# A change to a kernel

A Trainium2 kernel in raw Bass. Each change is traced through the code before it is run; then its result is given, and at the end why.

## The inputs

From the reference program:

~~~python
D_MODEL = 1024
BATCH = 1
SEQ = 256
DEPTH = 1
GRID_W = 64
CTX_LEN = 256
RET_HEADS = 4
RET_DK = 128
RET_DV = 128
RET_CHUNK = 128
WIN_HEADS = 8
WIN_KV_HEADS = 2
WIN_HEAD_DIM = 64
WINDOW = 128
WIN_BLOCK = 128
NA_HEADS = 8
NA_HEAD_DIM = 64
NA_ROWS_MAX = 8
NA_COLS = 16
N_EXPERTS = 16
EXPERT_HIDDEN = 1024
CAPACITY_FACTOR = 2
N_BRANCHES = 3
N_MOD = 6
ROPE_BASE = 10000.0
EPS = 1e-6
NEG_INF = -1e30
RET_QK = RET_HEADS * RET_DK
RET_V = RET_HEADS * RET_DV
WIN_Q = WIN_HEADS * WIN_HEAD_DIM
WIN_KV = WIN_KV_HEADS * WIN_HEAD_DIM
NA_W = NA_HEADS * NA_HEAD_DIM
IN_SPLITS = (('q_r', RET_QK), ('k_r', RET_QK), ('v_r', RET_V), ('g_r', RET_V),
             ('q_w', WIN_Q), ('k_w', WIN_KV), ('v_w', WIN_KV),
             ('q_n', NA_W), ('k_n', NA_W), ('v_n', NA_W),
             ('gates', N_BRANCHES * D_MODEL))
IN_COLS = 2 * RET_QK + 2 * RET_V + WIN_Q + 2 * WIN_KV + 3 * NA_W + N_BRANCHES * D_MODEL
KV_NAMES = ('k_r', 'v_r', 'k_w', 'v_w', 'k_n', 'v_n')
def setup_inputs(seed=0):
    out = dict(first_inputs(seed))
    for name, value in second_inputs(seed + 1).items():
        if name != "x":
            out[name + "_2"] = value
    return out
def setup_inputs(seed=0):
    import zlib
    import numpy as np
    out = dict(_drawn_inputs(seed))
    spreads = {}
    factors = {'b_mod': 3.349,
     'g_mix': 8.0,
     'g_ffn': 7.318,
     'ret_gn': 8.0,
     'win_sink': 8.0,
     'na_rpb': 8.0,
     'nsa_cmp_pos_2': 5.109,
     'nsa_q_gain_2': 8.0,
     'nsa_k_gain_2': 8.0,
     'rg_conv_b_2': 3.7,
     'rg_b_a_2': 64.0,
     'rg_b_x_2': 24.299}
    for name, (base, spread) in spreads.items():
        noise = np.random.default_rng([zlib.crc32(name.encode()), seed]).standard_normal(out[name].shape)
        drawn = base * np.exp(spread * noise) if base else spread * noise
        out[name] = __import__('jax').numpy.asarray(drawn.astype(out[name].dtype))
    for name, factor in factors.items():
        out[name] = (out[name] * factor).astype(out[name].dtype)
    return out
~~~

## The kernel

This version passes the check below. Parts that the changes do not touch are left out, as marked.

~~~python
from contextlib import ExitStack
# ... lines 2 to 7 stand in the diff
AX = mybir.AxisListType.X
P = 128
D = 1024
T = 256
KT = D // P
# ... lines 13 to 16 left out
EXPERTS, CAP = 16, 32
R_HEADS = 4
FFN_T = 22
RNN_T = 11
N_CMP = 15
# ... lines 22 to 27 stand in the diff
DECAY = {}
def lay(table, items):
    at = 0
# ... lines 31 to 43 left out
def plan_steps():
# ... lines 45 to 107 left out
    s += [("sum_sq", 6), ("apply", 6)]
    s += [("ffn_in", 1, i) for i in range(FFN_T)] + [("ffn_out", 1, j) for j in range(FFN_T // 2)]
    s += [("ffn_add", 1)]
# ... lines 111 to 117 stand in the diff
    one = {"mod", "kr", "qr", "vr", "gr", "kvw", "qw", "kn", "vn", "qn", "gate", "branch", "mix_out", "nkv", "nv",
           "cmp", "nsa_out", "ffn_in", "ffn_out", "rnn_in", "rnn_out"}
# ... lines 120 to 130 left out
    return keys
CHUNKS = chunk_keys()
# ... lines 133 to 146 stand in the diff
    jobs, last, emptied = {}, {}, {"act": 0, "dve": 0}
    turn = [0]
    def add(name, engine, bank=None, counted=True):
# ... lines 150 to 157 left out
        j.before = last.get(bank)
# ... lines 159 to 219 left out
def build(nc, w, small, out):
# ... lines 221 to 228 left out
    with ctx:
        def sb(name, shape, dt=F32):
# ... lines 231 to 240 stand in the diff
        silu_c = sb("silu_c", [P, 48])
        mod = sb("mod", [P, 48, 2])
        mod2 = sb("mod2", [P, 96])
        mod_a = sb("mod_a", [P, 7, 8])
# ... lines 245 to 251 stand in the diff
            return consts[0:rows, CONSTS[name][0]:CONSTS[name][0] + CONSTS[name][1]]
        def room(at, *shape, rows=P):
            size = 1
            for k in shape:
                size *= k
            v = arena[0:rows, at:at + size]
            if len(shape) == 2:
                v = v.rearrange("p (a b) -> p a b", a=shape[0])
            if len(shape) == 3:
                v = v.rearrange("p (a b c) -> p a b c", a=shape[0], b=shape[1])
            return v
# ... lines 263 to 287 left out
        hot_g = room(13408, 2, 512)
        x_cur, silu_g, hid, hid_t = room(14432, KT, CAP), room(14688, 512), room(15200, 512), room(15712, 4, 2 * CAP)
        qk = room(0, 3104)
# ... lines 291 to 297 stand in the diff
        n_p = room(10640, 3, 512)
        n_pt = [room(12176 + 1024 * i, 2, 2, T) for i in range(2)]
        cmp_p = room(14224, 2, 16, 15)
        cmp_pt = [room(14704 + 256 * i, T, rows=15) for i in range(2)]
# ... lines 302 to 309 stand in the diff
        bank = [ctx.enter_context(nc.psum_tensor(f"bank{i}", [P, 512], F32)) for i in range(8)]
        mods = bank[7]
        def mod_rows(b):
            return gates[:, 20:22, :].rearrange("p a b -> p (a b)") if b == 0 else norm_t[:, b % 2, :]
        landed = [sem(f"landed{i}") for i in range(SLOTS)]
        chunk_used = sem("chunk_used")
        job_done = sem("job_done")
# ... lines 317 to 322 stand in the diff
        sq_ready, std_ready, h_scaled, h_ready = sem("sq_ready"), sem("std_ready"), sem("h_scaled"), sem("h_ready")
        x_final = sem("x_final")
        sp_arg, sp_exp, sp_ready = sem("sp_arg"), sem("sp_exp"), sem("sp_ready")
        decay_arg, decay_exp, decay_ready = sem("decay_arg"), sem("decay_exp"), sem("decay_ready")
        roped = sem("roped")
        ret_sq_ready, ret_std, ret_ready = sem("ret_sq_ready"), sem("ret_std"), sem("ret_ready")
        max_ready, sink_ready, probs_ready = sem("max_ready"), sem("sink_ready"), sem("probs_ready")
        merged_ready = sem("merged_ready")
        aff_max, aff_ready, spread_ready = sem("aff_max"), sem("aff_ready"), sem("spread_ready")
        x_cur_ready, gate_up_done, silu_g_ready = sem("x_cur_ready"), sem("gate_up_done"), sem("silu_g_ready")
        hid_ready, hid_turned, hid_t_ready = sem("hid_ready"), sem("hid_turned"), sem("hid_t_ready")
        down_done, ye_taken, hot_g_ready = sem("down_done"), sem("ye_taken"), sem("hot_g_ready")
        flat_ready, n_sq_ready, n_std, n_normed = sem("flat_ready"), sem("n_sq_ready"), sem("n_std"), sem("n_normed")
        cmp_arg, cmp_exp, cmp_ready = sem("cmp_arg"), sem("cmp_exp"), sem("cmp_ready")
        n_max, n_ready = sem("n_max"), sem("n_ready")
        ffn_silu, conv_ready, rnn_tanh, rnn_sqrt_in, rnn_sqrt, rnn_ready = (
            sem("ffn_silu"), sem("conv_ready"), sem("rnn_tanh"), sem("rnn_sqrt_in"), sem("rnn_sqrt"),
            sem("rnn_ready"))
        out_landed = sem("out_landed")
# ... lines 342 to 348 left out
        X_JOBS = {1: [("mix_out", c) for c in range(4)], 2: [("combine", p) for p in range(4)],
                  4: [("nsa_out", c) for c in range(4)], 5: [("ffn_add", 0, p) for p in range(4)],
                  6: [("rnn_add", p) for p in range(4)]}
        NORM_GAIN = {0: ("g_mix", 0), 1: ("g_ffn", 0), 3: ("norm1", 0), 4: ("norm2", 0), 5: ("norm1", 8),
# ... lines 353 to 358 stand in the diff
            if ni == 1:
                return mod[:, 24 + k, 0:1]
            return mod2[:, SHIFT2[ni] + k:SHIFT2[ni] + k + 1]
        block = ctx.enter_context(nc.Block())
        @block.sync
        def _(sp_eng):
            eng = sp_eng
            rounds_a = FIRST_EXPERT // SLOTS_A
            first = w[0:rounds_a * SLOTS_A].rearrange("(r s) p f -> r s p f", s=SLOTS_A)
            for s in range(SLOTS_A):
                eng.dma_start(ring[:, s, :], first[0, s]).then_inc(landed[s], 16)
            with eng.Fori(1, rounds_a) as r:
                for s in range(SLOTS_A):
                    eng.wait_ge(chunk_used, r * SLOTS_A + (s + 1 - SLOTS_A))
                    eng.dma_start(ring[:, s, :], first[r, s]).then_inc(landed[s], 16)
            for c in range(rounds_a * SLOTS_A, FIRST_EXPERT):
                eng.wait_ge(chunk_used, c - SLOTS_A + 1)
                eng.dma_start(ring[:, slot_of(c), :], w[c]).then_inc(landed[slot_of(c)], 16)
            experts = w[FIRST_EXPERT:FIRST_SECOND].rearrange("(e s) p f -> e s p f", s=SLOTS)
            for s in range(SLOTS):
                if s < SLOTS_A:
                    eng.wait_ge(chunk_used, max(c for c in range(FIRST_EXPERT) if c % SLOTS_A == s) + 1)
                elif s == SLOTS_A:
                    eng.wait_ge(merged_ready, 4)
                eng.dma_start(ring[:, s, :], experts[0, s]).then_inc(landed[s], 16)
            with eng.Fori(1, EXPERTS) as e:
                for s in range(SLOTS):
# ... lines 386 to 399 stand in the diff
                eng.dma_start(out[:, 2 * p:2 * p + 2, :], X[:, 2 * p:2 * p + 2, :]).then_inc(out_landed, 16)
            eng.wait_ge(out_landed, 64)
        @block.gpsimd
        def _(eng):
            nc.gpsimd.memset(silu_c[:, 24:48], 0.0).then_inc(silu_ready, 1)
            eng.dma_start(cols[:, :], small["cols"]).then_inc(cols_landed, 16)
            eng.dma_start(consts[:, :], small["consts"]).then_inc(consts_landed, 16)
            eng.dma_start(decay_in, small["decay"]).then_inc(decay_landed, 16)
            eng.dma_start(wide[:, :, :], small["wide"]).then_inc(wide_landed, 16)
            eng.wait_ge(emptied["dve"], JOBS[("ret_s", 3, 1)].emptied)
            eng.dma_start(bias_n.rearrange("p h k q -> p (h k q)"), small["bias"]).then_inc(bias_landed, 16)
            eng.wait_ge(bias_landed, 16)
            eng.wait_ge(consts_landed, 16)
# ... lines 413 to 415 left out
            eng.wait_ge(emptied["dve"], JOBS[("combine", 3)].emptied)
            eng.dma_start(w2c, small["w2c"]).then_inc(w2_landed, 16)
        @block.tensor
        def _(pe):
            owed = [0]
            def mm(o, lhsT, rhs, start, stop, ends=None, grouped=False):
                i = nc.tensor.matmul(o, lhsT, rhs, start=start, stop=stop, skip_group_check=grouped)
                return settle(i, ends)
# ... lines 424 to 426 left out
            def settle(i, ends):
                if ends is not None:
                    i.then_inc(ends, 1)
                elif owed[0]:
                    i.then_inc(chunk_used, owed[0])
                    owed[0] = 0
                return i
            def chunk(key):
                c = CHUNK_NO[key]
                pe.wait_ge(landed[slot_of(c)], 16 * landed_count(c))
                return ring[:, slot_of(c), :].rearrange("p (k n) -> p k n", k=8)
            def begin(name):
                j = JOBS[name]
                if j.before is not None:
                    pe.wait_ge(emptied[j.before.engine], j.before.emptied)
# ... lines 442 to 449 stand in the diff
                for j in range(2):
                    for k in range(KT):
                        mm(b[:, j * n:(j + 1) * n], ck[:, k, j * P:(j + 1) * P], act(k), k == 0, k == KT - 1,
                           job_done if j == 1 and k == KT - 1 else None)
                owed[0] += 1
            def hx(k):
# ... lines 456 to 458 left out
            def key_tiles(x):
                ck = chunk(x)
# ... lines 461 to 466 left out
            def value_tiles(x, names, tokens):
                ck = chunk(x)
                for i, name in enumerate(names):
                    b = begin(name)
                    for j in range(2):
                        t = 2 * i + j
                        for k in range(KT):
                            mm(b[:, j * T:(j + 1) * T], H[:, k, t * P:(t + 1) * P], ck[:, k, :], k == 0, k == KT - 1,
                               job_done if j == 1 and k == KT - 1 else None)
                owed[0] += 1
            def step_sum_sq(ni):
# ... lines 478 to 489 left out
            def step_mod(blk, k):
                ck = ring[:, slot_of(CHUNK_NO[("mod", blk, k)]), :]
# ... lines 492 to 504 left out
            def step_mod_out(blk):
# ... lines 506 to 509 left out
            def step_kr(c):
                if c == 0:
                    h_is(0)
                key_tiles(("kr", c))
# ... lines 514 to 531 left out
            def step_kvw():
                ck = chunk(("kvw",))
# ... lines 534 to 591 left out
            def step_branch(ch, br):
                ck = chunk(("branch", ch, br)).rearrange("p k n -> p (k n)").rearrange("p (k n) -> p k n", k=4)
# ... lines 594 to 643 left out
            def step_experts():
# ... lines 645 to 650 left out
                before = [landed_count(FIRST_EXPERT + s) - 1 for s in range(SLOTS)]
                mm = nc.tensor.matmul
                with pe.Fori(0, EXPERTS // 4) as i:
                    for u in range(4):
# ... lines 655 to 662 left out
                        pe.sem_inc(chunk_used, 1)
# ... lines 664 to 669 left out
                        for c in range(4):
                            s = KT + c
                            pe.wait_ge(landed[s], i * 64 + 16 * (before[s] + u + 1))
                            ck = ring[:, s, :].rearrange("p (k n) -> p k n", k=2)
                            for kk in range(2):
                                k = 2 * c + kk
                                for j in range(4):
# ... lines 677 to 679 left out
                                    if kk == 0 and j == 3 and c:
                                        last.then_inc(chunk_used, 1)
                        last.then_inc(down_done, 1)
                        pe.wait_ge(down_done, i * 4 + (u + 1))
                        pe.sem_inc(chunk_used, 1)
                pe.wait_ge(ye_taken, EXPERTS + 1)
            def step_combine(p):
# ... lines 687 to 689 left out
                for i in range(2):
                    n = 2 * p + i
                    for j in range(4):
# ... lines 693 to 712 stand in the diff
                if part == 0:
                    pe.wait_ge(flat_ready, kv + 1)
                    cmp_bank[0] = begin(("cmp", kv))
# ... lines 716 to 722 left out
            def step_cmp_k():
# ... lines 724 to 738 left out
            def step_cmp_s():
                pe.wait_ge(n_normed, 7)
                for half in range(2):
                    b = begin(("cmp_s", half))
                    rows = slice(64 * half, 64 * half + 64)
                    for qt in range(2):
                        for qi in range(8):
                            gp, at = qi // 4, (qt * 8 + qi) * N_CMP
# ... lines 747 to 749 left out
            def step_nsa_s(u):
                h, qt = u // 2, u % 2
                qi, half, gp = nsa_head(h)
                rows = slice(64 * half, 64 * half + 64)
# ... lines 754 to 758 left out
            def step_nsa_t(u):
# ... lines 760 to 768 left out
                for kt in range(qt + 1):
                    for br in range(2):
                        at = (2 * kt + br) * P
                        tr(b[:, at:at + P], n_p[:, u % 3, br * nk + kt * P:br * nk + (kt + 1) * P],
                           job_done if kt == qt and br else None)
            def step_nsa_o(h):
                qi, half, gp = nsa_head(h)
# ... lines 776 to 782 left out
                for br in range(2):
                    mm(b[:, P:T], v_s[br][:, 1, g * 64:g * 64 + 64], pt[:, 1, br, P:T], False, br == 1,
                       job_done if br else None)
# ... lines 786 to 797 stand in the diff
                for kk in range(2):
                    k = 2 * j + kk
                    if k == n_k:
# ... lines 801 to 815 stand in the diff
                b = begin(("rnn_gate", n))
                mine = [(i, x) for i, x in enumerate(GATE_TILES) if x[0] == n]
                for i, (_, wh, k) in mine:
# ... lines 819 to 822 left out
                    ck = chunk(("gates", i // 16)).rearrange("p k n -> p (k n)")
                    ks = [x[2] for _, x in mine if x[1] == wh]
                    mm(b[:, wh * T:(wh + 1) * T], ck[:, i % 16 * P:(i % 16 + 1) * P], u_c[:, k, :], k == ks[0],
                       k == ks[-1], job_done if (i, (n, wh, k)) == mine[-1] else None)
                if n == RNN_T - 1:
# ... lines 828 to 834 stand in the diff
                     "vr": step_vr, "gr": whole("gr"), "kvw": step_kvw, "qw": whole("qw"),
                     "kn": lambda c: key_tiles(("kn", c)), "vn": step_vn, "qn": whole("qn"), "gate": whole("gate"),
                     "ret_s": step_ret_s, "ret_o": step_ret_o, "ret_mean": step_ret_mean, "ret_var": step_ret_var,
                     "att_s": step_att_s, "att_t": step_att_t, "att_o": step_att_o, "branch": step_branch,
# ... lines 839 to 845 stand in the diff
                     "rnn_out": step_rnn_out}
            for name, *args in STEPS:
                if name in parts:
                    parts[name](*args)
        @block.scalar
        def _(act):
            f = nc.scalar.activation
            def job(name):
                act.wait_ge(job_done, JOBS[name].no)
                return bank[JOBS[name].bank]
            def takes(i, name):
                assert JOBS[name].engine == "act"
                i.then_inc(emptied["act"], 1)
# ... lines 859 to 862 left out
            def step_sum_sq(ni):
# ... lines 864 to 876 left out
                act.wait_ge(emptied["dve"], JOBS[("sum_sq", ni)].emptied)
                f(norm_t[:, 1, 0:n], norm_t[:, 0, 0:n], ACT.Sqrt).then_inc(std_ready, 1)
            def step_apply(ni):
                if ni == 2:
                    return
# ... lines 882 to 891 stand in the diff
                act.wait_ge(decay_landed, 16)
                for h in range(R_HEADS):
# ... lines 894 to 901 left out
            def step_kr(c):
# ... lines 903 to 965 left out
            def step_nkv(kv):
# ... lines 967 to 974 left out
            def step_nqk(i):
                act.wait_ge(emptied["dve"], JOBS[("nqk", i)].emptied)
                square_part(i, 512)
            def step_nnorm(i):
# ... lines 979 to 986 left out
            def step_ngate():
                takes(f(n_gate.rearrange("p t n -> p (t n)"), job(("ngate",))[:, 0:96], ACT.Sigmoid), ("ngate",))
            def step_cmp(kv, part):
# ... lines 990 to 996 left out
            def step_nsa_s(u):
# ... lines 998 to 1004 left out
                for br in range(2):
                    i = f(n_p[:, u % 3, br * nk:(br + 1) * nk], b[:, br * nk:(br + 1) * nk], ACT.Exp,
                          bias=stat[:, s + br:s + br + 1], accum_out=stat[:, s + 2 + br:s + 3 + br])
                takes(i, ("nsa_s", u))
            def step_nsa_t(u):
                h, qt = u // 2, u % 2
                b = job(("nsa_t", u))
                if h >= 2:
                    act.wait_ge(job_done, JOBS[("nsa_o", h - 2)].no)
# ... lines 1014 to 1020 left out
            def step_ffn_in(l, i):
                b = job(("ffn_in", l, i))
                if i >= 2:
                    act.wait_ge(emptied["dve"], JOBS[("ffn_in", l, i - 2)].emptied)
                f(ffn_g[:, i % 2, :], b[:, 0:T], ACT.Silu).then_inc(ffn_silu, 1)
# ... lines 1026 to 1029 left out
            def step_rnn_gate(n):
                b = job(("rnn_gate", n))
                f(rec[:, n, :], b[:, 0:T], ACT.Sigmoid, bias=col("b_a", n)).then_inc(act_step, 1)
                takes(f(inp[:, n, :], b[:, T:2 * T], ACT.Sigmoid, bias=col("b_x", n)), ("rnn_gate", n))
            def step_rnn_scan():
                act.wait_ge(conv_ready, RNN_T)
                act.wait_ge(act_step, RNN_T)
                for i in range(RNN_T):
                    f(thr[:, i, :], rec[:, i, :], ACT.Tanh, scale=sp[:, 6, 8 + i:9 + i]).then_inc(act_step, 1)
                for i in range(RNN_T):
                    act.wait_ge(act_step, RNN_T + i + 1)
                    f(rec[:, i, :], rec[:, i, :], ACT.Exp, scale=sp[:, 7, 8 + i:9 + i]).then_inc(rnn_tanh, 1)
# ... lines 1042 to 1048 stand in the diff
                     "ret_var": step_ret_var, "att_s": step_att_s, "att_t": step_att_t, "tok_major": step_tok_major,
                     "router": step_router, "pick": step_pick, "gather": step_gather, "pick_t": step_pick_t,
                     "experts": step_experts, "mod_row": step_mod_row, "nkv": step_nkv, "nqk": step_nqk,
# ... lines 1052 to 1058 left out
        def _(dve):
            v = nc.vector
            steps = [0]
            def link(i):
                steps[0] += 1
                i.then_inc(dve_step, 1)
                dve.wait_ge(dve_step, steps[0])
            def job(name):
                dve.wait_ge(job_done, JOBS[name].no)
                return bank[JOBS[name].bank]
            def takes(i, name):
                assert JOBS[name].engine == "dve"
                i.then_inc(emptied["dve"], 1)
# ... lines 1072 to 1079 left out
            def step_sum_sq(ni):
# ... lines 1081 to 1085 left out
                takes(v.tensor_scalar(norm_t[:, 0, 0:n], b[:, 0:n], 1.0 / D, EPS, ALU.mult, ALU.add), ("sum_sq", ni))
# ... lines 1087 to 1092 left out
            def step_apply(ni):
                if ni == 0:
                    finish_std(0)
                for k in range(KT):
# ... lines 1097 to 1102 left out
                    if ni == 0:
                        v.scalar_tensor_tensor(H[:, k, T:2 * T], ctx_in[:, k, :], mod_a[:, 2, k:k + 1],
# ... lines 1105 to 1110 stand in the diff
                link(v.tensor_scalar(sp[:, 2, :], a, -1.0, None, ALU.mult))
                v.tensor_tensor(sp[:, 0, :], a, sp[:, 2, :], ALU.max).then_inc(sp_arg, 1)
# ... lines 1113 to 1135 left out
            def gain_of(ni):
                name, at = NORM_GAIN[ni]
                return col(name, at, 8)
            def step_mod_out(blk):
                b = job(("mod_out", blk))[:, :].rearrange("p (i j r) -> p j i r", i=4, j=4)
                if blk < 3:
                    dst = mod[:, 16 * blk:16 * blk + 16, :].rearrange("p (j i) m -> p j i m", j=4)
                    bias = col("b_mod", 16 * blk, 16).rearrange("p (j i) -> p j i", j=4)
                    for m in range(2):
                        o = v.tensor_tensor(dst[:, :, :, m], b[:, :, :, m], bias, ALU.add)
                else:
                    at = 16 * (blk - 3)
# ... lines 1148 to 1156 left out
                elif blk == MOD_BLOCKS - 1:
                    for ni in (3, 4, 5, 6):
                        at = SHIFT2[ni] + 8
# ... lines 1160 to 1243 left out
            def step_att_o(i):
                na, hd, _ = att_unit(2 * i)
                t, half = att_head(na, hd)
                rows = slice(64 * half, 64 * half + 64)
                takes(v.tensor_copy((y_n if na else y_w)[rows, t, :], job(("att_o", i))[rows, 0:T]), ("att_o", i))
            def step_branch(ch, br):
                if ch == 0 and br == 0:
                    taken(("gate", 11))
                for p in range(2):
                    name = ("branch", ch, br, p)
                    at = 4 * ch + 2 * p
                    g = gates[:, 8 * br + at:8 * br + at + 2, :]
                    takes(v.tensor_tensor(g, g, two(job(name)), ALU.mult), name)
                if br == 2:
                    taken(name)
                    for p in range(2):
                        at = 4 * ch + 2 * p
# ... lines 1261 to 1328 left out
            def step_nkv(kv):
                taken(("nkv", kv))
                f4 = win_f[kv]
                for half in range(2):
                    rows = slice(64 * half, 64 * half + 64)
# ... lines 1334 to 1340 left out
            def step_nqk(i):
                takes(v.tensor_copy(qk[:, i * 512:(i + 1) * 512], job(("nqk", i))[:, :]), ("nqk", i))
            def step_nnorm(i):
# ... lines 1344 to 1346 left out
                takes(v.tensor_scalar(rs, b[:, 0:n], 1.0 / 64, EPS, ALU.mult, ALU.add), ("nnorm", i))
# ... lines 1348 to 1350 left out
                    stat[:, 40:41] if i < 6 else col("k_gain", 0))
                if i == 2:
                    link(v.tensor_scalar(stat[:, 40:41], col("q_gain"), 0.125, None, ALU.mult))
                z = qk[:, i * 512:i * 512 + n]
                v.scalar_tensor_tensor(z, z, gain, rs, ALU.mult, ALU.mult).then_inc(n_normed, 1)
            def step_nv(i):
                takes(v.tensor_copy(v_s[i], two(job(("nv", i)))), ("nv", i))
            def step_cmp_k():
                takes(v.tensor_copy(qk[:, 3072:3102], job(("cmp_k",))[:, 0:30]), ("cmp_k",))
            def step_cmp_v():
# ... lines 1361 to 1405 left out
                z = n_p[:, u % 3, 0:2 * nk].rearrange("p (a b) -> p a b", a=2)
                v.tensor_tensor(z, z, each(stat[:, s + 4:s + 6], nk), ALU.mult).then_inc(n_ready, 1)
# ... lines 1408 to 1420 stand in the diff
            def step_rnn_in(i):
# ... lines 1422 to 1432 left out
            def step_rnn_scan():
                for i in range(RNN_T):
# ... lines 1435 to 1439 left out
                    link(v.tensor_tensor(inp[:, i, :], inp[:, i, :], u_c[:, i, :], ALU.mult))
                for i in range(RNN_T):
# ... lines 1442 to 1452 stand in the diff
                     "tok_major": step_tok_major, "router": step_router, "affinity": step_affinity, "pick": step_pick,
                     "gather": step_gather, "pick_t": step_pick_t, "experts": step_experts, "combine": step_combine,
                     "nkv": step_nkv, "nqk": step_nqk, "nnorm": step_nnorm, "nv": step_nv, "cmp_k": step_cmp_k,
                     "cmp_v": step_cmp_v, "cmp_s": step_cmp_s, "nsa_s": step_nsa_s, "nsa_t": step_nsa_t,
                     "nsa_o": step_nsa_o, "nsa_out": step_nsa_out, "ffn_in": step_ffn_in, "ffn_add": step_ffn_add,
                     "rnn_in": step_rnn_in, "rnn_scan": step_rnn_scan, "rnn_add": step_rnn_add}
            for name, *args in STEPS:
                if name in parts:
                    parts[name](*args)
# ... lines 1462 to 1525 left out
def column_pack(np, i):
    def tiles(x):
        return x.reshape(-1, P).T
# ... lines 1529 to 1533 left out
    parts = {"c_both": both, "c_2": tiles(i["c_2"][0]), "b_mod": tiles(i["b_mod"][0]),
# ... lines 1535 to 1543 left out
def constant_pack(np):
# ... lines 1545 to 1562 left out
    cq, ck = p % 64, t % 64
    start = np.clip(cq - 8, 0, 48)
    na = np.where((ck[None] >= start[:, None]) & (ck[None] < start[:, None] + 16), 0, NEG)
    ends = np.arange(N_CMP) * 16 + 31
    seen = ends[None, None, :] <= q2
    parts = {"ident": np.eye(P), "ones": np.ones((P, P)), "half_ones": np.kron(np.eye(2), np.ones((64, 64))),
# ... lines 1569 to 1573 left out
    key = (p[:, None, None] + P * np.arange(2)[None, :, None])
    decay = np.concatenate([x.reshape(P, -1) for x in (np.maximum(k - key, 0), np.maximum(key - k, 0), k + T - key,
                                                       T - k + key)], axis=1)
# ... lines 1577 to 1582 left out
    consts, decay = constant_pack(np)
    def feature_major(x):
        return np.ascontiguousarray(x.T.reshape(8, P, T).transpose(1, 0, 2))
    rows = np.arange(4)
# ... lines 1587 to 1589 left out
    bias = i["na_rpb"][0][:, ri[:, None, :, None], ci[None, :, None, :]].reshape(8, 2, P, T)
    wide = np.concatenate([i["w_router"][0], i["nsa_w_in_2"][0][:, 2560:2608]], axis=1)
# ... lines 1592 to 1605 left out
~~~

## The check

Each version is built for the chip and then run in the instruction-level simulator with its race detector on. The run must end, and the outputs must be finite and agree with the reference within bounds. A version can fail by a data race, a semaphore race, a deadlock, NaN or inf, wrong values, a read of memory that it has not written, or a refusal by the build. The simulator fills memory that was never written with NaN and refuses most reads of bytes that still belong to an earlier tile. The race detector takes semaphore waits and drains, with what follows from them, as order. Queue order serves between TensorE's matmuls and transposes, except in the row-tile case below; on another engine it does not order a compute instruction's write after an earlier compute instruction's read, whatever the distance. It also counts as data races, when nothing orders them, two engines on one PSUM bank and 32-partition quadrant, reads included; two matmuls from different row tiles of one tiling mode into one bank and quadrant; and two Pool instructions in which different Q7 cores both read or both write the same 16 partitions, the cores being counted from each operand's start partition. A wait on an engine's compute instruction covers its earlier compute instructions. Most reads of SBUF or PSUM bytes last written under another tensor's name are refused, padding included.

## Change 1, to the kernel above

~~~diff
--- before.py
+++ after.py
@@ -2,6 +2,7 @@
 import concourse.bass as bass
 from concourse import mybir
 F32 = mybir.dt.float32
+F32R = mybir.dt.float32r
 U32 = mybir.dt.uint32
 ALU = mybir.AluOpType
 ACT = mybir.ActivationFunctionType
@@ -22,6 +23,7 @@
 NSA_HEADS = 16
 CHUNK = 2048
 SLOTS_A, SLOTS = 6, 12
+SLOTS_B, SPLITS = 9, 3
 MOD_BLOCKS = 9
 COLS = {}
 CONSTS = {}
@@ -111,7 +113,21 @@
     return s
 def gate_tiles():
     return [(n, w, k) for n in range(RNN_T) for w in range(2) for k in range(max(0, n - 1), min(RNN_T, n + 2))]
-STEPS = plan_steps()
+SPLIT_STEPS = {"nkv", "nqk", "nv", "nsa_out", "ffn_in", "ffn_out", "rnn_in", "rnn_out"}
+def with_splits(steps):
+    uses = [x for x in steps if x[0] in SPLIT_STEPS]
+    ahead = SPLITS - 1
+    s, n = [], 0
+    for x in steps:
+        if x[0] == "sum_sq" and x[1] == 2:
+            s += [("split", u) for u in uses[0:ahead]]
+        if x[0] in SPLIT_STEPS:
+            if n + ahead < len(uses):
+                s.append(("split", uses[n + ahead]))
+            n += 1
+        s.append(x)
+    return s, uses
+STEPS, SPLIT_USES = with_splits(plan_steps())
 GATE_TILES = gate_tiles()
 N_GATE_CHUNKS = -(-len(GATE_TILES) // 16)
 def chunk_keys():
@@ -133,14 +149,19 @@
 CHUNK_NO = {k: i for i, k in enumerate(CHUNKS)}
 FIRST_EXPERT = CHUNK_NO[("expert", 0, 0)]
 FIRST_SECOND = FIRST_EXPERT + 12 * EXPERTS
+SPLIT_NO = {u: i for i, u in enumerate(SPLIT_USES)}
 def slot_of(c):
-    return c % SLOTS_A if c < FIRST_EXPERT else (c - FIRST_EXPERT) % SLOTS
+    if c < FIRST_EXPERT:
+        return c % SLOTS_A
+    return (c - FIRST_EXPERT) % SLOTS if c < FIRST_SECOND else (c - FIRST_SECOND) % SLOTS_B
 def landed_count(c):
     if c < FIRST_EXPERT:
         return c // SLOTS_A + 1
     s = slot_of(c)
     before = len(range(s, FIRST_EXPERT, SLOTS_A)) if s < SLOTS_A else 0
-    return before + (c - FIRST_EXPERT) // SLOTS + 1
+    if c < FIRST_SECOND:
+        return before + (c - FIRST_EXPERT) // SLOTS + 1
+    return before + EXPERTS + (c - FIRST_SECOND) // SLOTS_B + 1
 class Job:
     pass
 def plan_jobs():
@@ -231,10 +252,20 @@
             return ctx.enter_context(nc.sbuf_tensor(name, shape, dt))
         def sem(name):
             return ctx.enter_context(nc.semaphore(name))
-        ring = sb("ring", [P, SLOTS, CHUNK])
+        twins = {}
+        def sb_twin(name, shape):
+            at = -(-nc.sbuf_base // 32) * 32
+            t = sb(name, shape)
+            twins[t.name] = nc.alloc_sbuf_tensor_at(name + "_r", shape, F32R, offset=at)
+            return t
+        def r(ap):
+            return bass.AP(twins[ap.tensor.name], ap.offset, ap.ap)
+        ring = sb_twin("ring", [P, SLOTS, CHUNK])
+        H = sb_twin("H", [P, KT, 2 * T])
+        arena = sb_twin("arena", [P, 16896])
         X = sb("X", [P, KT, T])
-        H = sb("H", [P, KT, 2 * T])
         SQ = H[:, :, T:2 * T]
+        H_HI, H_LO = H[:, :, T:2 * T], H[:, :, 0:T]
         cols = sb("cols", [P, N_COLS])
         consts = sb("consts", [P, N_CONSTS])
         wide = sb("wide", [P, KT, 64])
@@ -245,7 +276,6 @@
         norm_t = sb("norm_t", [P, 2, 2 * T])
         sp = sb("sp", [P, 8, 19])
         stat = sb("stat", [P, 64])
-        arena = sb("arena", [P, 16896])
         def col(name, i=0, width=1):
             return cols[:, COLS[name][0] + i:COLS[name][0] + i + width]
         def const(name, rows=P):
@@ -291,7 +321,7 @@
         n_sq, n_rs = room(3104, 2, 512), room(4128, 2, 512)
         win_f = [room(5152 + 1024 * i, 4, T) for i in range(2)]
         flat = [room(7200 + 960 * i, 16, 4, 15) for i in range(2)]
-        o_n = room(5152, KT, T)
+        o_n, o_lo = room(5152, KT, T), room(7200, KT, T)
         hid_c = room(9120, 2, 2, 60)
         v_c = room(9360, 4, 64, rows=15)
         v_s = [room(9616 + 512 * i, 2, T) for i in range(2)]
@@ -302,8 +332,8 @@
         n_gate = room(15216, 2, 48)
         cmp_m = room(15312, 2, 16)
         w2c = room(15344, 4, 64).rearrange("p (a b) n -> p a b n", a=2)
-        ffn_h = room(0, FFN_T, T)
-        ffn_g = room(5632, 2, T)
+        ffn_h, ffn_lo = room(0, FFN_T, T), room(5632, FFN_T, T)
+        ffn_g, ffn_p = room(11264, 2, T), room(11776, 2, T)
         gelu_g, u_in, u_c = room(0, RNN_T, T), room(2816, RNN_T, T + 3), room(5665, RNN_T, T)
         rec, inp = room(8481, RNN_T, T), room(11297, RNN_T, T)
         thr, rnn_d = room(2816, RNN_T, T), room(14113, 2, T)
@@ -317,6 +347,7 @@
         emptied = {"act": sem("act_emptied"), "dve": sem("dve_emptied")}
         x_landed, ctx_landed, cols_landed = sem("x_landed"), sem("ctx_landed"), sem("cols_landed")
         consts_landed, decay_landed, wide_landed = sem("consts_landed"), sem("decay_landed"), sem("wide_landed")
+        hi_ready, lo_ready, h_split = sem("hi_ready"), sem("lo_ready"), sem("h_split")
         bias_landed, bias_ready, w2_landed = sem("bias_landed"), sem("bias_ready"), sem("w2_landed")
         dve_step, act_step = sem("dve_step"), sem("act_step")
         silu_ready, mod_done, sq_x, sq_ctx = sem("silu_ready"), sem("mod_done"), sem("sq_x"), sem("sq_ctx")
@@ -353,6 +384,8 @@
                      6: ("norm2", 8)}
         SHIFT2 = {3: 0, 4: 24, 5: 48, 6: 72}
         H_COUNT = {0: 16, 1: 24, 3: 32, 4: 40, 5: 48, 6: 56}
+        def split_slots(key):
+            return ring[:, SLOTS_B + SPLIT_NO[key] % SPLITS, :], ring[:, slot_of(CHUNK_NO[key]), :]
         def shift_of(ni, k):
             if ni == 0:
                 return mod[:, k, 0:1]
@@ -386,14 +419,17 @@
                     eng.wait_ge(chunk_used, e * SLOTS + (FIRST_EXPERT + s + 1 - SLOTS))
                     eng.dma_start(ring[:, s, :], experts[e, s]).then_inc(landed[s], 16)
             rest = len(CHUNKS) - FIRST_SECOND
-            rounds_b = rest // SLOTS
-            second = w[FIRST_SECOND:FIRST_SECOND + rounds_b * SLOTS].rearrange("(r s) p f -> r s p f", s=SLOTS)
-            with eng.Fori(0, rounds_b) as r:
-                for s in range(SLOTS):
-                    eng.wait_ge(chunk_used, r * SLOTS + (FIRST_SECOND + s + 1 - SLOTS))
+            rounds_b = rest // SLOTS_B
+            second = w[FIRST_SECOND:FIRST_SECOND + rounds_b * SLOTS_B].rearrange("(r s) p f -> r s p f", s=SLOTS_B)
+            for s in range(SLOTS_B):
+                eng.wait_ge(chunk_used, FIRST_SECOND - SLOTS + s + 1)
+                eng.dma_start(ring[:, s, :], second[0, s]).then_inc(landed[s], 16)
+            with eng.Fori(1, rounds_b) as r:
+                for s in range(SLOTS_B):
+                    eng.wait_ge(chunk_used, r * SLOTS_B + (FIRST_SECOND + s + 1 - SLOTS_B))
                     eng.dma_start(ring[:, s, :], second[r, s]).then_inc(landed[s], 16)
-            for c in range(FIRST_SECOND + rounds_b * SLOTS, len(CHUNKS)):
-                eng.wait_ge(chunk_used, c - SLOTS + 1)
+            for c in range(FIRST_SECOND + rounds_b * SLOTS_B, len(CHUNKS)):
+                eng.wait_ge(chunk_used, c - SLOTS_B + 1)
                 eng.dma_start(ring[:, slot_of(c), :], w[c]).then_inc(landed[slot_of(c)], 16)
             for p in range(4):
                 eng.wait_ge(emptied["dve"], JOBS[("ffn_add", 1, p)].emptied)
@@ -442,8 +478,31 @@
                 return bank[j.bank]
             def in_sbuf(name):
                 pe.wait_ge(emptied[JOBS[name].engine], JOBS[name].emptied)
-            def h_is(ni):
-                pe.wait_ge(h_ready, H_COUNT[ni])
+            def h_is(ni, k=KT - 1):
+                if ni >= 3:
+                    pe.wait_ge(h_split, 8 * (ni - 3) + k + 1)
+                else:
+                    pe.wait_ge(h_ready, H_COUNT[ni])
+            def split_chunk(key, n):
+                pe.wait_ge(lo_ready, SPLIT_NO[key] + 1)
+                return [x.rearrange("p (k n) -> p k n", k=n) for x in split_slots(key)]
+            def mm3(o, a, b, start, stop, ends=None, grouped=False):
+                mm(o, r(a[0]), r(b[0]), start, False, grouped=grouped)
+                mm(o, r(a[0]), r(b[1]), False, False, grouped=grouped)
+                return mm(o, r(a[1]), r(b[0]), False, stop, ends, grouped)
+            def tiles3(x, act, ni=None):
+                hi, lo = split_chunk(x, 8)
+                b = begin(x)
+                for j in range(2):
+                    for k in range(KT):
+                        if j == 0 and ni is not None:
+                            h_is(ni, k)
+                        n = slice(j * P, (j + 1) * P)
+                        mm3(b[:, j * T:(j + 1) * T], (hi[:, k, n], lo[:, k, n]), act(k), k == 0, k == KT - 1,
+                            job_done if j == 1 and k == KT - 1 else None)
+                owed[0] += 1
+            def h3(k):
+                return H_HI[:, k, :], H_LO[:, k, :]
             def tiles(x, n, act, name=None):
                 ck = chunk(x)
                 b = begin(name or x)
@@ -693,20 +752,28 @@
                         mm(b[:, i * T:(i + 1) * T], y_tok[:, j, n * P:(n + 1) * P], hot_t[:, j, :], j == 0, j == 3,
                            job_done if i == 1 and j == 3 else None)
             def step_nkv(kv):
-                h_is(3)
-                tiles(("nkv", kv), T, hx)
+                tiles3(("nkv", kv), h3, 3)
             def step_nnorm(i):
                 pe.wait_ge(n_sq_ready, i + 1)
                 n = 512 if i < 6 else 30
                 mm(begin(("nnorm", i))[:, 0:n], half_ones, n_sq[:, i % 2, 0:n], True, True, job_done)
             def step_nv(i):
-                value_tiles(("nv", i), [("nv", i)], 2)
+                hi, lo = split_chunk(("nv", i), 8)
+                b = begin(("nv", i))
+                for j in range(2):
+                    t = slice(j * P, (j + 1) * P)
+                    for k in range(KT):
+                        mm3(b[:, j * T:(j + 1) * T], (H_HI[:, k, t], H_LO[:, k, t]), (hi[:, k, :], lo[:, k, :]), k == 0,
+                            k == KT - 1, job_done if j == 1 and k == KT - 1 else None)
+                owed[0] += 1
             def step_ngate():
                 b = begin(("ngate",))
                 for t in range(2):
                     for k in range(KT):
-                        mm(b[:, t * 48:t * 48 + 48], H[:, k, t * P:(t + 1) * P], wide[:, k, 16:64], k == 0, k == KT - 1,
-                           job_done if t == 1 and k == KT - 1 else None)
+                        for part in range(2):
+                            mm(b[:, t * 48:t * 48 + 48], h3(k)[part][:, t * P:(t + 1) * P], wide[:, k, 16:64],
+                               k == 0 and part == 0, k == KT - 1 and part == 1,
+                               job_done if t == 1 and k == KT - 1 and part == 1 else None)
             cmp_bank = [None]
             def step_cmp(kv, part):
                 ck = chunk(("cmp", kv, part))
@@ -786,12 +853,11 @@
             def step_nsa_out(c):
                 if c == 0:
                     in_sbuf(("nsa_o", NSA_HEADS - 1))
-                tiles(("nsa_out", c), T, lambda k: o_n[:, k, :])
+                tiles3(("nsa_out", c), lambda k: (o_n[:, k, :], o_lo[:, k, :]))
             def step_ffn_in(l, i):
-                h_is(4 if l == 0 else 6)
-                tiles(("ffn_in", l, i), T, hx)
+                tiles3(("ffn_in", l, i), h3, 4 + 2 * l)
             def rows_out(key, j, n_k, act, adds):
-                ck = chunk(key).rearrange("p k n -> p (k n)").rearrange("p (k n) -> p k n", k=2)
+                hi, lo = split_chunk(key, 2)
                 if j == 0:
                     for p in range(4):
                         begin(adds[p])
@@ -801,15 +867,16 @@
                         break
                     for n in range(KT):
                         o = bank[4 + n // 2][:, n % 2 * T:n % 2 * T + T]
-                        mm(o, ck[:, kk, n * P:(n + 1) * P], act(k), k == 0 and n % 2 == 0, k == n_k - 1,
-                           job_done if k == n_k - 1 and n % 2 else None, grouped=True)
+                        at = slice(n * P, (n + 1) * P)
+                        mm3(o, (hi[:, kk, at], lo[:, kk, at]), act(k), k == 0 and n % 2 == 0, k == n_k - 1,
+                            job_done if k == n_k - 1 and n % 2 else None, grouped=True)
                 owed[0] += 1
             def step_ffn_out(l, j):
                 in_sbuf(("ffn_in", l, 2 * j + 1))
-                rows_out(("ffn_out", l, j), j, FFN_T, lambda k: ffn_h[:, k, :], [("ffn_add", l, p) for p in range(4)])
+                rows_out(("ffn_out", l, j), j, FFN_T, lambda k: (ffn_h[:, k, :], ffn_lo[:, k, :]),
+                         [("ffn_add", l, p) for p in range(4)])
             def step_rnn_in(i):
-                h_is(5)
-                tiles(("rnn_in", i), T, hx)
+                tiles3(("rnn_in", i), h3, 5)
             seen = [-1]
             def step_rnn_gate(n):
                 pe.wait_ge(conv_ready, min(n + 2, RNN_T))
@@ -828,7 +895,8 @@
                     owed[0] += 1
             def step_rnn_out(j):
                 pe.wait_ge(rnn_ready, min(2 * j + 2, RNN_T))
-                rows_out(("rnn_out", j), j, RNN_T, lambda k: gelu_g[:, k, :], [("rnn_add", p) for p in range(4)])
+                rows_out(("rnn_out", j), j, RNN_T, lambda k: (gelu_g[:, k, :], u_c[:, k, :]),
+                         [("rnn_add", p) for p in range(4)])
             def whole(name):
                 return lambda *a: tiles((name,) + a, T, hx)
             parts = {"sum_sq": step_sum_sq, "mod": step_mod, "mod_out": step_mod_out, "kr": step_kr, "rot": step_rot, "qr": whole("qr"),
@@ -839,7 +907,7 @@
                      "mix_out": step_mix_out, "tok_major": step_tok_major, "router": step_router,
                      "affinity": step_affinity, "pick": step_pick, "gather": step_gather, "pick_t": step_pick_t,
                      "experts": step_experts, "combine": step_combine, "nkv": step_nkv,
-                     "nqk": whole("nqk"), "nnorm": step_nnorm, "nv": step_nv, "ngate": step_ngate, "cmp": step_cmp,
+                     "nqk": lambda i: tiles3(("nqk", i), h3), "nnorm": step_nnorm, "nv": step_nv, "ngate": step_ngate, "cmp": step_cmp,
                      "cmp_k": step_cmp_k, "cmp_v": step_cmp_v, "cmp_s": step_cmp_s, "nsa_s": step_nsa_s,
                      "nsa_t": step_nsa_t, "nsa_o": step_nsa_o, "nsa_out": step_nsa_out, "ffn_in": step_ffn_in,
                      "ffn_out": step_ffn_out, "rnn_in": step_rnn_in, "rnn_gate": step_rnn_gate,
@@ -882,10 +950,22 @@
                 done = H_COUNT[ni] - (16 if ni == 0 else 8)
                 for k in range(KT):
                     act.wait_ge(h_scaled, done + (2 * k + 1 if ni == 0 else k + 1))
+                    if ni >= 3:
+                        f(r(H_HI[:, k, :]), H[:, k, 0:T], ACT.Identity, bias=shift_of(ni, k)).then_inc(h_ready, 1)
+                        continue
                     f(H[:, k, 0:T], H[:, k, 0:T], ACT.Identity, bias=shift_of(ni, k)).then_inc(h_ready, 1)
                     if ni == 0:
                         act.wait_ge(h_scaled, 2 * k + 2)
                         f(H[:, k, T:2 * T], H[:, k, T:2 * T], ACT.Identity, bias=mod[:, k, 1:2]).then_inc(h_ready, 1)
+            def step_split(key):
+                c, n = CHUNK_NO[key], SPLIT_NO[key]
+                act.wait_ge(landed[slot_of(c)], 16 * landed_count(c))
+                if n >= SPLITS:
+                    act.wait_ge(chunk_used, CHUNK_NO[SPLIT_USES[n - SPLITS]] + 1)
+                else:
+                    act.wait_ge(chunk_used, FIRST_SECOND)
+                hi, lo = split_slots(key)
+                f(r(hi), lo, ACT.Copy).then_inc(hi_ready, 1)
             def step_decay():
                 act.wait_ge(sp_arg, 1)
                 f(sp[:, 1, :], sp[:, 0, :], ACT.Exp, scale=-1.0).then_inc(sp_exp, 1)
@@ -1042,7 +1122,7 @@
                 for i in range(RNN_T):
                     act.wait_ge(rnn_sqrt_in, i + 1)
                     f(thr[:, i, :], thr[:, i, :], ACT.Sqrt).then_inc(rnn_sqrt, 1)
-            parts = {"sum_sq": step_sum_sq, "apply": step_apply, "decay": step_decay, "kr": step_kr,
+            parts = {"sum_sq": step_sum_sq, "apply": step_apply, "split": step_split, "decay": step_decay, "kr": step_kr,
                      "qr": evac("qr", q_r), "gr": evac("gr", g_r, ACT.Silu), "kvw": step_kvw,
                      "qw": evac("qw", q_w, scale=0.125), "qn": evac("qn", q_n, scale=0.125),
                      "gate": evac("gate", gates, ACT.Sigmoid), "ret_o": step_ret_o, "ret_mean": step_ret_mean,
@@ -1105,6 +1185,15 @@
                                                norm_t[:, 0, T:2 * T], ALU.mult, ALU.mult).then_inc(h_scaled, 1)
                 if ni == 2:
                     dve.wait_ge(x_final, 8)
+                if ni >= 3:
+                    for k in range(KT):
+                        dve.wait_ge(h_ready, H_COUNT[ni] - 7 + k)
+                        v.scalar_tensor_tensor(r(H_LO[:, k, :]), H[:, k, 0:T], shift_of(ni, k), H_HI[:, k, :], ALU.add,
+                                               ALU.subtract).then_inc(h_split, 1)
+            def step_split(key):
+                dve.wait_ge(hi_ready, SPLIT_NO[key] + 1)
+                hi, lo = split_slots(key)
+                v.tensor_tensor(r(lo), lo, hi, ALU.subtract).then_inc(lo_ready, 1)
             def step_decay():
                 dve.wait_ge(cols_landed, 16)
                 a = cols[:, COLS["decays"][0]:COLS["decays"][0] + 19]
@@ -1408,13 +1497,18 @@
             def step_nsa_o(h):
                 qi, half, _ = nsa_head(h)
                 rows = slice(64 * half, 64 * half + 64)
-                takes(v.tensor_copy(o_n[rows, qi, :], job(("nsa_o", h))[rows, 0:T]), ("nsa_o", h))
+                b = job(("nsa_o", h))[rows, 0:T]
+                link(v.tensor_copy(r(o_n[rows, qi, :]), b))
+                takes(v.tensor_tensor(r(o_lo[rows, qi, :]), b, o_n[rows, qi, :], ALU.subtract), ("nsa_o", h))
             def step_nsa_out(c):
                 add_to_x(("nsa_out", c), lambda n: mod2[:, 16 + n:17 + n], 2 * c)
             def step_ffn_in(l, i):
                 b = job(("ffn_in", l, i))
                 dve.wait_ge(ffn_silu, FFN_T * l + i + 1)
-                takes(v.tensor_tensor(ffn_h[:, i, :], ffn_g[:, i % 2, :], b[:, T:2 * T], ALU.mult), ("ffn_in", l, i))
+                p = ffn_p[:, i % 2, :]
+                link(v.tensor_tensor(p, ffn_g[:, i % 2, :], b[:, T:2 * T], ALU.mult))
+                link(v.tensor_copy(r(ffn_h[:, i, :]), p))
+                takes(v.tensor_tensor(r(ffn_lo[:, i, :]), p, ffn_h[:, i, :], ALU.subtract), ("ffn_in", l, i))
             def step_ffn_add(l):
                 for p in range(4):
                     add_to_x(("ffn_add", l, p), lambda n: mod2[:, 48 * l + 40 + n:48 * l + 41 + n], 2 * p)
@@ -1442,11 +1536,14 @@
                     dve.wait_ge(rnn_sqrt, i + 1)
                     link(v.tensor_tensor(inp[:, i, :], inp[:, i, :], thr[:, i, :], ALU.mult))
                     link(v.tensor_tensor_scan(u_c[:, i, :], rec[:, i, :], inp[:, i, :], 0.0, ALU.mult, ALU.add))
-                    v.tensor_tensor(gelu_g[:, i, :], gelu_g[:, i, :], u_c[:, i, :], ALU.mult).then_inc(rnn_ready, 1)
+                    link(v.tensor_tensor(u_c[:, i, :], gelu_g[:, i, :], u_c[:, i, :], ALU.mult))
+                    link(v.tensor_copy(r(gelu_g[:, i, :]), u_c[:, i, :]))
+                    v.tensor_tensor(r(u_c[:, i, :]), u_c[:, i, :], gelu_g[:, i, :], ALU.subtract).then_inc(rnn_ready, 1)
             def step_rnn_add():
                 for p in range(4):
                     add_to_x(("rnn_add", p), lambda n: mod2[:, 48 + 16 + n:48 + 17 + n], 2 * p)
-            parts = {"sum_sq": step_sum_sq, "apply": step_apply, "decay": step_decay, "mod_out": step_mod_out,
+            parts = {"sum_sq": step_sum_sq, "apply": step_apply, "split": step_split, "decay": step_decay,
+                     "mod_out": step_mod_out,
                      "rot": step_rot, "vr": values("vr", v_r), "vn": values("vn", v_n), "kvw": step_kvw, "kn": step_kn,
                      "ret_s": step_ret_s, "ret_mean": step_ret_mean, "ret_var": step_ret_var, "att_s": step_att_s,
                      "att_t": step_att_t, "att_o": step_att_o, "branch": step_branch, "mix_out": step_mix_out,
~~~

### Trace

1. Hunks in order.
- `F32R` is added; `SLOTS_B, SPLITS = 9, 3`.
- `with_splits` inserts `("split", u)` steps, two before `("sum_sq", 2)`, then one two uses ahead.
- `slot_of` and `landed_count` use 9 slots from `FIRST_SECOND` on.
- `sb_twin` gives `ring`, `H` and `arena` each a second tensor `name + "_r"` of dtype F32R at the same offset; `r(ap)` moves a view onto it. `H_HI` is the same bytes as `SQ`.
- `o_lo` at 7200, `ffn_lo` at 5632, `ffn_g` at 11264, `ffn_p` at 11776.
- Semaphores `hi_ready`, `lo_ready`, `h_split`; `split_slots` gives hi in slots 9 to 11 and lo in the landed slot.
- The SP loader for the second part runs over 9 slots.
- TensorE: `mm3`, `tiles3`, `split_chunk`, new `h_is`, used by nkv, nqk, nv, nsa_out, ffn, rnn; ngate sums two parts.
- ScalarE: `r(H_HI)` write, `step_split`.
- VectorE: `r(H_LO)`, `step_split`, hi/lo writes in nsa_o, ffn_in, rnn_scan.

2. Loader waits. Expert 15 uses slot s for chunk `FIRST_SECOND - 12 + s`. The first round waits `chunk_used >= FIRST_SECOND - SLOTS + s + 1`, exactly that chunk consumed. Round r=1, s=0 waits `FIRST_SECOND + 1`, chunk `FIRST_SECOND` consumed. The tail waits `c - 9 + 1`. `landed_count(FIRST_SECOND)` is `before + 16 + 1`: sixteen expert landings plus this one. The numbers agree.

3. Does the split pipeline close a cycle? ScalarE split n≥3 waits `chunk_used >= CHUNK_NO[use n-3] + 1`, and it is issued just before step use n-2. `settle` pays `owed` on the next matmul without `ends`. After use n-3 that is at latest the first matmul of use n-2, which needs `lo_ready >= n-1`, produced by a split issued earlier. Where use n-2 calls `begin`, it also waits on the emptying of the bank's previous job, planned at an earlier step, so ahead of split n in both queues. For use 0 (`nkv 0`), split 2 has n<3 and waits `chunk_used >= FIRST_SECOND`, met at the end of the experts. Split n also needs its chunk landed, which needs chunk c-9 consumed. The order of cmp and gates chunks in lines 45 to 107 is left out, so the distance is not checkable. No cycle appears in the printed lines.

4. Slot ordering inside a split. ScalarE reads lo after `landed`, writes hi, increments `hi_ready`. VectorE waits `hi_ready >= n+1`, then overwrites lo. TensorE waits `lo_ready >= n+1`. The next DMA into the lo slot waits `chunk_used`, raised by a later matmul. The next write of hi slot `9 + n % 3` waits for use n-3 consumed, which follows VectorE's read of hi through `lo_ready`. Each semaphore has one incrementing engine. Every pair is ordered.

5. `h_split` counts. ni=3 gives 1..8 and `h_is(3, k)` waits `k + 1`. ni=6 waits `24 + k + 1`, up to 32. VectorE waits `h_ready >= H_COUNT[3] - 7 + k`, 25 to 32; ScalarE's count stands at 24 after ni=1 and adds 8. `4 + 2 * l` gives 4 and 6. nqk, nv and ngate carry no wait of their own and follow nkv's k=7 wait on the TensorE queue. Consistent.

6. PSUM flags. In `mm3` only the first matmul carries `start`. In `tiles3` group j=0 ends before group j=1 starts. In `rows_out`, `k == 0 and n % 2 == 0` clears the bank. For odd n the first of the three matmuls finds clear bits and overwrites, and the next two add. This is the idiom of the Trainium skill, "PSUM — Partial Sum Buffer": one `first_mm` per bank, disjoint columns. Sound.

7. Space. `ffn_lo` runs 5632 to 11264 (22×256), `ffn_g` to 11776, `ffn_p` to 12288, under 16896. `o_lo` runs 7200 to 9248 over `flat` and part of `hid_c`, whose last reads are in the cmp steps, partly left out. The twins add no bytes. `at` rounds `nc.sbuf_base` up to 32; whether `sb` aligns identically is not printed.

8. Operand legality. ScalarE and VectorE write SBUF as float32r, a 4-byte type. In `step_nsa_o`, `b` is PSUM and `o_n` is SBUF: one PSUM input only. In `step_split` both SBUF inputs start at partition 0. Every `mm3` passes float32r on both sides. On float32r outputs of ScalarE and VectorE, or a builder check on them, the Trainium skill does not say; this stays open as a risk of refusal.

9. Under which name is each read byte last written? The check refuses most reads of bytes last written under another tensor's name. `r()` builds the view on `twins[...]`, the tensor `ring_r`, while `split_slots` returns views of `ring`. Split 0, key `("nkv", 0)`:
- ScalarE: `f(r(hi), lo, ACT.Copy)` reads `lo` as `ring`, written by the DMA as `ring`. Allowed. It writes slot 9 as `ring_r`.
- VectorE: `v.tensor_tensor(r(lo), lo, hi, ALU.subtract)` reads `hi` without `r`, so as `ring`. The `hi_ready` wait makes ScalarE's `ring_r` write the last one to those 2048 columns.
Nothing rewrites slot 9 under `ring` between the two. The read is of bytes last written under another name, on every schedule.

10. Is anything met earlier? Before split 0 the twins are never touched, and all changed steps lie after `("sum_sq", 2)`. Split 0 is the first use of `r`. TensorE's reads in `tiles3` use `r(hi)` and `r(lo)`, both written as `ring_r`, but they wait on `lo_ready`, which the refused instruction would raise.

11. The same pattern recurs later. `scalar_tensor_tensor(r(H_LO...), ..., H_HI[:, k, :], ...)` reads `H_HI` as `H` after an `H_r` write. `step_ngate` reads `h3(k)[part]` as `H`, both halves written as `H_r`. `o_n`, `ffn_h` and `gelu_g` are each written through `r` and read plain in the next subtraction. Each is a further instance of step 9.

12. Same-engine neighbours. In nsa_o and ffn_in, `link` separates each write from its read. `ffn_p[:, i % 2]` is rewritten two trips later; the `link` waits of trip i+1 cover the earlier read. `H_HI` shares bytes with `SQ`: the writer of `SQ` in `step_sum_sq` is left out, so its order against TensorE's reads of `H_HI` cannot be traced, and it would come after step 9 in any case.

13. Weighing. The waits, counts and PSUM flags close. A refusal at build over float32r is possible, but no printed line or stated rule shows it. The cross-name read in VectorE's `step_split` follows from printed lines and the check's own rule, holds on every schedule, and is the first changed access reached, unless the simulator treats the twin as the same owner. The forecast is a refused read of bytes held under another tensor's name.

Verdict before the run: it reads memory that it has not written, or goes out of bounds (chance of passing: 30 in 100).

### Result

The version read memory that it had not written, or went out of bounds.

~~~text
RuntimeError: Attempt to read data for sbuf tensor ring (id: 6) accessed memory that's potentially conflicting with
  - ring_r_49 (line 259, 
~~~

## Trying a fix

Steps 9 and 11 already found this. The refused name `ring` is the plain view `hi`, and `ring_r_49` is its twin, allocated at line 259; the message is cut after that number. Plain reads of twin-written bytes need `r()`. In `step_ngate`, float32 `wide` needs a plain float32 partner.

~~~diff
--- before.py
+++ after.py
@@ -323,4 +323,5 @@
         flat = [room(7200 + 960 * i, 16, 4, 15) for i in range(2)]
         o_n, o_lo = room(5152, KT, T), room(7200, KT, T)
+        h_full = room(10640, KT, T)
         hid_c = room(9120, 2, 2, 60)
         v_c = room(9360, 4, 64, rows=15)
@@ -771,8 +772,6 @@
                 for t in range(2):
                     for k in range(KT):
-                        for part in range(2):
-                            mm(b[:, t * 48:t * 48 + 48], h3(k)[part][:, t * P:(t + 1) * P], wide[:, k, 16:64],
-                               k == 0 and part == 0, k == KT - 1 and part == 1,
-                               job_done if t == 1 and k == KT - 1 and part == 1 else None)
+                        mm(b[:, t * 48:t * 48 + 48], h_full[:, k, t * P:(t + 1) * P], wide[:, k, 16:64], k == 0,
+                           k == KT - 1, job_done if t == 1 and k == KT - 1 else None)
             cmp_bank = [None]
             def step_cmp(kv, part):
@@ -952,4 +951,6 @@
                     act.wait_ge(h_scaled, done + (2 * k + 1 if ni == 0 else k + 1))
                     if ni >= 3:
+                        if ni == 3:
+                            f(h_full[:, k, :], H[:, k, 0:T], ACT.Identity, bias=shift_of(ni, k))
                         f(r(H_HI[:, k, :]), H[:, k, 0:T], ACT.Identity, bias=shift_of(ni, k)).then_inc(h_ready, 1)
                         continue
@@ -1189,10 +1190,10 @@
                     for k in range(KT):
                         dve.wait_ge(h_ready, H_COUNT[ni] - 7 + k)
-                        v.scalar_tensor_tensor(r(H_LO[:, k, :]), H[:, k, 0:T], shift_of(ni, k), H_HI[:, k, :], ALU.add,
+                        v.scalar_tensor_tensor(r(H_LO[:, k, :]), H[:, k, 0:T], shift_of(ni, k), r(H_HI[:, k, :]), ALU.add,
                                                ALU.subtract).then_inc(h_split, 1)
             def step_split(key):
                 dve.wait_ge(hi_ready, SPLIT_NO[key] + 1)
                 hi, lo = split_slots(key)
-                v.tensor_tensor(r(lo), lo, hi, ALU.subtract).then_inc(lo_ready, 1)
+                v.tensor_tensor(r(lo), lo, r(hi), ALU.subtract).then_inc(lo_ready, 1)
             def step_decay():
                 dve.wait_ge(cols_landed, 16)
@@ -1500,5 +1501,5 @@
                 b = job(("nsa_o", h))[rows, 0:T]
                 link(v.tensor_copy(r(o_n[rows, qi, :]), b))
-                takes(v.tensor_tensor(r(o_lo[rows, qi, :]), b, o_n[rows, qi, :], ALU.subtract), ("nsa_o", h))
+                takes(v.tensor_tensor(r(o_lo[rows, qi, :]), b, r(o_n[rows, qi, :]), ALU.subtract), ("nsa_o", h))
             def step_nsa_out(c):
                 add_to_x(("nsa_out", c), lambda n: mod2[:, 16 + n:17 + n], 2 * c)
@@ -1509,5 +1510,5 @@
                 link(v.tensor_tensor(p, ffn_g[:, i % 2, :], b[:, T:2 * T], ALU.mult))
                 link(v.tensor_copy(r(ffn_h[:, i, :]), p))
-                takes(v.tensor_tensor(r(ffn_lo[:, i, :]), p, ffn_h[:, i, :], ALU.subtract), ("ffn_in", l, i))
+                takes(v.tensor_tensor(r(ffn_lo[:, i, :]), p, r(ffn_h[:, i, :]), ALU.subtract), ("ffn_in", l, i))
             def step_ffn_add(l):
                 for p in range(4):
@@ -1539,5 +1540,5 @@
                     link(v.tensor_tensor(u_c[:, i, :], gelu_g[:, i, :], u_c[:, i, :], ALU.mult))
                     link(v.tensor_copy(r(gelu_g[:, i, :]), u_c[:, i, :]))
-                    v.tensor_tensor(r(u_c[:, i, :]), u_c[:, i, :], gelu_g[:, i, :], ALU.subtract).then_inc(rnn_ready, 1)
+                    v.tensor_tensor(r(u_c[:, i, :]), u_c[:, i, :], r(gelu_g[:, i, :]), ALU.subtract).then_inc(rnn_ready, 1)
             def step_rnn_add():
                 for p in range(4):
~~~

Every printed read of twin-written bytes now uses the twin, and the ngate matmul reads `h_full`, written plainly by ScalarE before `h_ready` and covered for TensorE through `h_split`. `h_full` takes 10640 to 12688, the place of `n_p` and part of `n_pt`, so ngate must precede `nsa_s`, which is likely but left out. Mixed float32 and float32r inputs on VectorE, or a hidden plain read, are the remaining risks. A pass is somewhat more likely than not. Chance of passing: 66 in 100.

The patched version passed the check.

The run confirms that the version passes with the twin's name on VectorE's reads of the high parts and with `h_full` for ngate; it was not run on a chip. No run tested a hunk alone. In the subtractions the patch only quiets the check. The ngate hunk gives up the sum of two parts. Splitting `wide` too would be another way. Placing `h_full` over `n_p` rests on a guess at the left-out step order.

## Why change 1 failed

The check's rule decides the case: most reads of bytes last written under another tensor's name are refused, VectorE's plain read of `hi` among them. Before the change `ring`, `H` and `arena` had no twins, so each byte was read under the name it was written with.

For `hi` the repair changes only the tensor name and dtype of the view: the address and the `hi_ready` wait are unchanged. By the code, write and read are ordered and both dtypes cover the same slot, so likely only the checker objects.

The trace in hindsight. Step 9 decided it, and step 11 listed the further instances, all changed in the patched version. Their refusals were not run, since the failing version stopped earlier.

Step 10 is false in "all changed steps lie after `("sum_sq", 2)`": `with_splits` puts splits 0 and 1 before that step. Step 13 is false in calling VectorE's read "the first changed access reached": ScalarE's changed `f(r(hi), lo, ACT.Copy)` comes before it, as step 9 itself says. Step 3 is false for the first nine chunks of the second part in "needs chunk c-9 consumed": there the loader waits for chunk c-12, as step 2 says. The finding stands.

The runs settle step 8's doubt, as the build accepted the float32r operands, and step 13's, as the simulator treats the twin as a separate owner. Steps 3 and 9 took `("nkv", 0)` as the first use, although the lines of `plan_steps` that would show it are left out. The points that steps 3, 7 and 12 left open on left-out lines gave no failure in the patched version.

To carry over. When a change lays a second tensor of another dtype over an existing one, list every read of the shared bytes and check that it uses the name of the last writer. In hi/lo splits, check the subtraction that reads back the high part just written through the alias.
